# A change to a kernel

A Trainium2 kernel in raw Bass. Each change is traced through the code before it is run; then its result is given, and at the end why.

## The inputs

From the reference program:

~~~python
D_MODEL = 1024
BATCH = 1
SEQ = 512
DEPTH = 1
CHUNK = 64
HEAD_DIM = 64
D_A = 384
HEADS_A = D_A // HEAD_DIM
D_B = 256
HEADS_B = D_B // HEAD_DIM
D_C = 384
HEADS_C = D_C // HEAD_DIM
D_MIX = D_A + D_B + D_C
IN_COLS = 2 * D_A + 3 * D_B + 2 * D_C
CONV_A_WIDTH = 31
CONV_B_WIDTH = 3
SG_BLOCK = 128
PEER_HEADS = 8
D_KEY = 256
N_KEYS = 128
N_EXPERTS = N_KEYS * N_KEYS
TOPK = 16
PEER_BLOCK = 128
PLE_DIM = 256
EPS = 1e-6
D_MIX_2 = D_MODEL
SB_HEADS = 8
SB_HEAD_DIM = 64
SB_WIDTH = SB_HEADS * SB_HEAD_DIM
POOL_WINDOWS = (2, 4, 8, 16)
POOL_GROUPS = len(POOL_WINDOWS)
POOL_WIDTH = D_MIX_2 - SB_WIDTH
POOL_GROUP_DIM = POOL_WIDTH // POOL_GROUPS
IN_PROJ_COLS = 3 * SB_WIDTH + POOL_WIDTH
Q_BLOCK = 128
N_MEM = 256
MEM_HEADS = 4
MEM_HEAD_DIM = D_MODEL // MEM_HEADS
N_EXPERTS_2 = 32
TOP_K = 4
D_FF = D_MODEL
SWIGLU_LIMIT = 7.0
SWIGLU_ALPHA = 1.702
MOE_BLOCK = 128
RMS_EPS = 1e-5
_drawn_inputs = setup_inputs
def setup_inputs(seed=0):
    out = dict(first_inputs(seed))
    for name, value in second_inputs(seed + 1).items():
        if name != "x":
            out[name + "_2"] = value
    return out
def setup_inputs(seed=0):
    import zlib
    import numpy as np
    out = dict(_drawn_inputs(seed))
    spreads = {}
    factors = {'ln_c_b': 2.682,
     'g_mem_q_2': 2.695,
     'b_expert_in_2': 8.0,
     'b_expert_out_2': 8.0,
     'ln_a_b': 2.706,
     'g_ple': 2.695,
     'g_ffn': 3.083}
    for name, (base, spread) in spreads.items():
        noise = np.random.default_rng([zlib.crc32(name.encode()), seed]).standard_normal(out[name].shape)
        drawn = base * np.exp(spread * noise) if base else spread * noise
        out[name] = jnp.asarray(drawn.astype(out[name].dtype))
    for name, factor in factors.items():
        out[name] = (out[name] * factor).astype(out[name].dtype)
    return out
~~~

## The kernel

This version passes the check below. Parts that the changes do not touch are left out, as marked.

~~~python
from contextlib import ExitStack
import numpy as np
import concourse.bass as bass
from concourse import mybir
ALU = mybir.AluOpType
ACT = mybir.ActivationFunctionType
F32 = mybir.dt.float32
BF16 = mybir.dt.bfloat16
I32 = mybir.dt.int32
U32 = mybir.dt.uint32
AX = mybir.AxisListType.X
P = 128
S = 512
D = 1024
NT = S // P
KD = D // P
NC = 512
D_A, D_B, D_C = 384, 256, 384
TA, TB, TC = D_A // P, D_B // P, D_C // P
# ... lines 20 to 22 left out
HH = 16
PH = 8
NK = 128
TOPK = 16
# ... lines 27 to 30 left out
PADU = 16
# ... lines 32 to 34 left out
NE = 32
EK = 4
# ... lines 37 to 39 left out
NBP = 48
LEAST_LIVE = S * EK // P
GRP = 8
LOWEST = -3.0e38
# ... lines 44 to 50 stand in the diff
_Q = {}
_n = 0
for _name, _w in (("g_mix", KD), ("conv_a_w", TA * WA), ("conv_a_b", TA), ("ln_a_g", TA), ("ln_a_b", TA),
# ... lines 54 to 58 left out
def constants():
# ... lines 60 to 62 left out
    def put(name, a):
        o, w = _C[name]
        c[:, o:o + w] = a
    put("ident", p == m)
    put("lt", p < m)
    put("gt", p > m)
# ... lines 69 to 75 stand in the diff
    put("rcount", np.concatenate([1.0 / np.minimum(t + 1, w) for w in WINS])[None, :])
    put("eps", np.array([[EPS1, EPS2]]))
    return c
# ... lines 79 to 86 left out
def build(nc, t, out):
    ctx = ExitStack()
    with ctx:
        def sb(name, shape, dt=F32):
            return ctx.enter_context(nc.sbuf_tensor(name, shape, dt))
        def sem(name):
            return ctx.enter_context(nc.semaphore(name))
        wring = [sb(f"wring{i}", [P, KD * NC]) for i in range(4)]
        X = sb("work", [P, 4 * KD * NC])
        h = sb("h", [P, NT, D])
        aT = sb("aT", [P, KD, S])
        tok = sb("tok", [P, NT, D])
# ... lines 99 to 102 left out
        stat = sb("stat", [P, 64])
        bank = ctx.enter_context(nc.psum_tensor("banks", [P, 8, NC], F32))
        def const(name, lo=0, hi=None):
            o, w = _C[name]
            return cst[:, o + lo:o + (w if hi is None else hi)]
        def param(name, lo=0, hi=None):
            o, w = _Q[name]
# ... lines 110 to 116 stand in the diff
        act_done = sem("act_done")
        pool_done = sem("pool_done")
        first_in = sem("first_in")
        late_in = sem("late_in")
# ... lines 121 to 124 left out
        def steps(eng, labels):
            s = Steps(at[eng], labels)
            at[eng] = s.end()
            return s
        def cols(w, lo, n=NC, k=KD):
# ... lines 130 to 150 left out
        def dense(jobs, before_sp=None, after_dve=None):
            pe = steps("pe", range(len(jobs)))
            dv = steps("dve", [j for j, job in enumerate(jobs) if job[3] == "dve"])
            ac = steps("act", [j for j, job in enumerate(jobs) if job[3] == "act"])
# ... lines 155 to 161 left out
                def _(sp):
                    if before_sp:
                        before_sp(sp)
                    for c, j in last_of.items():
                        sp.wait_ge(pe_done, pe[j])
                        load_chunk(sp, c + 4)
                @block.tensor
                def _(eng):
                    seen = set()
                    for j, (c, mms, _, _, _, _) in enumerate(jobs):
                        if c not in seen:
                            wait_chunk(eng, c)
                            seen.add(c)
                        if j >= 8:
                            eng.wait_ge(*evacuated(j - 8))
                        for i, (dst, lhsT, rhs, start, stop) in enumerate(mms):
                            mm = nc.tensor.matmul(dst(j % 8), lhsT, rhs, start=start, stop=stop)
                        mm.then_inc(pe_done, 1)
# ... lines 180 to 188 left out
                def _(eng):
                    evacuate(eng, "dve", dv, dve_done)
                @block.scalar
                def _(eng):
                    evacuate(eng, "act", ac, act_done)
        def whole(n=NC, rows=P):
            return lambda b: bank[0:rows, b, 0:n]
        def t_job(c, col, src, n, who, evac, after=None, m=P):
# ... lines 197 to 200 left out
        def tok_job(c, col, n, src, tt, who, evac, after=None):
# ... lines 202 to 206 left out
        def normalise(src, ntt, eps_col, gain, dst, dstT, row=None, row_ap=None, sp_work=None):
            ac = steps("act", [("sq", i) for i in range(ntt)] + ["sd"] + [("out", k) for k in range(1, KD, 2)])
# ... lines 209 to 216 left out
                def _(sp):
                    if row_ap is not None:
                        sp.dma_start(grow[:, :], row_ap.to_broadcast([P, D])).then_inc(row_in, 16)
                    if sp_work:
                        sp_work(sp)
                @block.scalar
                def _(eng):
                    for i in range(ntt):
                        nc.scalar.activation(dst[:, i, :], src[:, i, :], ACT.Square,
                                             accum_out=ss[:, i:i + 1]).then_inc(act_done, 1)
                    eng.wait_ge(act_done, ac["sq", ntt - 1])
                    nc.scalar.activation(sd, ss, ACT.Sqrt, scale=1.0 / D,
                                         bias=const("eps", eps_col, eps_col + 1)).then_inc(act_done, 1)
                    for k in range(1, KD, 2):
                        eng.wait_ge(pe_done, pe[k])
                        g = 1.0 if gain is None else gain[:, k:k + 1]
                        nc.scalar.activation(dstT[:, k, 0:ntt * P], bank[:, k, 0:ntt * P], ACT.Copy,
                                             scale=g).then_inc(act_done, 1)
# ... lines 235 to 258 left out
                def _(eng):
                    for k in range(KD):
                        for i in range(ntt):
                            if k == 0:
                                eng.wait_ge(dve_done, dv["scale", i])
                            mm = nc.tensor.transpose(bank[:, k, i * P:(i + 1) * P], dst[:, i, k * P:(k + 1) * P], ident)
                        mm.then_inc(pe_done, 1)
        def final_norm(src, eps_col, row_ap, dst, junk, done_sp=None):
            ac = steps("act", [("sq", i) for i in range(NT)] + ["sd"])
# ... lines 268 to 273 left out
                def _(sp):
                    sp.dma_start(grow[:, :], row_ap.to_broadcast([P, D])).then_inc(row_in, 16)
                    if done_sp:
                        done_sp(sp, dv)
                @block.scalar
                def _(eng):
                    for i in range(NT):
                        nc.scalar.activation(junk[:, i, :], src[:, i, :], ACT.Square,
                                             accum_out=ss[:, i:i + 1]).then_inc(act_done, 1)
                    eng.wait_ge(act_done, ac["sq", NT - 1])
                    nc.scalar.activation(sd, ss, ACT.Sqrt, scale=1.0 / D,
                                         bias=const("eps", eps_col, eps_col + 1)).then_inc(act_done, 1)
                @block.vector
                def _(eng):
                    eng.wait_ge(act_done, ac["sd"])
                    nc.vector.reciprocal(rstd, sd).then_inc(dve_done, 1)
                    eng.wait_ge(dve_done, dv["rstd"])
                    eng.wait_ge(row_in, row_at)
                    for i in range(NT):
                        nc.vector.scalar_tensor_tensor(out=dst[:, i, :], in0=src[:, i, :], scalar=rstd[:, i:i + 1],
                                                       in1=grow[:, :], op0=ALU.mult, op1=ALU.mult).then_inc(dve_done, 1)
        def add_to_h(tt, lo, n=NC):
# ... lines 296 to 300 left out
        def region(lo, n):
            return X[:, lo:lo + n]
# ... lines 303 to 322 left out
        VAL, GATE, BG, CG, XB, U = 0, TA, 2 * TA, 2 * TA + TB, 2 * TA + 2 * TB, 2 * TA + 3 * TB
        with nc.Block() as block:
            @block.sync
            def _(sp):
                sp.dma_start(h[:, :, :], t["x"][0].rearrange("(t p) d -> p t d", p=P)).then_inc(first_in, 16)
                sp.dma_start(cst[:, :], t["consts"][:, :]).then_inc(first_in, 16)
                sp.dma_start(par[:, :], t["params"][:, :]).then_inc(first_in, 16)
                load_chunk(sp, 0)
                load_chunk(sp, 1)
                sp.dma_start(wsT[:, :, :], t["w_s_T"][:, :, :]).then_inc(late_in, 16)
                sp.dma_start(lnc[:, 0:D_C], t["ln_c_g"][0:1, :].to_broadcast([P, D_C])).then_inc(late_in, 16)
                sp.dma_start(lnc[:, D_C:2 * D_C], t["ln_c_b"][0:1, :].to_broadcast([P, D_C])).then_inc(late_in, 16)
                load_chunk(sp, 2)
                load_chunk(sp, 3)
                sp.wait_ge(first_in, 48)
# ... lines 338 to 347 left out
        VJ = 8 + NT - 1
        NJ = len(jobs)
# ... lines 350 to 353 left out
        def over(x, n):
            return x.rearrange("p (g o) -> p g o", o=1).to_broadcast([P, x.shape[1], n])
# ... lines 356 to 358 left out
        dv = steps("dve", [("pad", c) for c in range(TA)] + [("glu", c) for c in range(TA)]
                   + [x for k in range(WA) for x in V_LN.get(k, []) + [("tap", k, c) for c in range(TA)]]
                   + [("u1", i) for i in range(TC)] + [("u2", i) for i in range(TC)]
                   + [("am", c) for c in range(TA)] + [("ar", c) for c in range(TA)]
                   + [("as", c) for c in range(TA)])
        ac = steps("act", [x for j in range(NJ) for x in [("z", j)] + (["vsq"] if j == VJ + 1 else [])
# ... lines 365 to 367 left out
        po = steps("pool", ["ws", "pad"] + [("g", c) for c in range(TB)]
                   + [("t", k, c) for k in range(WB) for c in range(TB)]
                   + [("s", k, c) for k in range(1, WB) for c in range(TB)] + [("out", c) for c in range(TB)])
        with nc.Block() as block:
            @block.sync
            def _(sp):
                for c in range(5):
                    sp.wait_ge(pe_done, pe["z", max(j for j in range(NJ) if jobs[j][0] == c)])
                    load_chunk(sp, C_IN + c + 4)
# ... lines 377 to 468 left out
            def _(eng):
# ... lines 470 to 483 left out
                eng.wait_ge(act_done, ac["z", NJ - 1])
                eng.wait_ge(dve_done, dv["vb"])
                eng.wait_ge(pool_done, po["ws"])
# ... lines 487 to 498 left out
                for c in range(TA):
                    eng.wait_ge(act_done, ac["asq", c])
                    if c == 0:
                        eng.wait_ge(dve_done, dv["u1", TC - 1])
                        eng.wait_ge(dve_done, dv["am", TA - 1])
# ... lines 504 to 506 left out
            def _(eng):
                eng.wait_ge(late_in, mixer_at)
                eng.tensor_tensor(wsT[:, :, :], wsT[:, :, :],
                                  const("wsmask").rearrange("p (o i) -> p o i", o=1).to_broadcast([P, HC, P]),
                                  ALU.mult).then_inc(pool_done, 1)
                eng.memset(yb_in[:, :, 0:WB - 1], 0.0).then_inc(pool_done, 1)
                for c in range(TB):
                    eng.wait_ge(act_done, ac["z", made[XB + c]])
                    eng.tensor_tensor(yb_in[:, c, WB - 1:LB], zT[:, CG + c, :], zT[:, XB + c, :], ALU.mult).then_inc(pool_done, 1)
                eng.wait_ge(pool_done, po["g", TB - 1])
                dst = [zT[:, CG:CG + TB, :], zT[:, XB:XB + TB, :], yb_t]
                for k in range(WB):
                    for c in range(TB):
                        w = param("conv_b_w", c * WB + k, c * WB + k + 1)
                        eng.tensor_scalar(dst[k][:, c, :], yb_in[:, c, k:k + S], w, None, ALU.mult).then_inc(pool_done, 1)
                for k in range(1, WB):
                    for c in range(TB):
                        eng.wait_ge(pool_done, po["t", k, c] if k == 1 else po["s", k - 1, c])
                        if k > 1:
                            eng.wait_ge(pool_done, po["t", k, c])
                        eng.tensor_tensor(dst[0][:, c, :], dst[0][:, c, :], dst[k][:, c, :], ALU.add).then_inc(pool_done, 1)
                for c in range(TB):
# ... lines 529 to 545 stand in the diff
                for c in range(2):
                    sp.wait_ge(pe_done, pe["q", 4 * c + 3])
                    load_chunk(sp, C_Q + c + 4)
            @block.tensor
            def _(eng):
                eng.wait_ge(late_in, keys_at)
                for g in range(HH + 1):
                    if g < HH:
                        if g % 4 == 0:
                            wait_chunk(eng, C_Q + g // 4)
                        if g >= 4:
                            eng.wait_ge(act_done, ac["q", g - 4])
# ... lines 558 to 562 left out
                    if g:
                        s = g - 1
                        eng.wait_ge(act_done, ac["q", s])
# ... lines 566 to 572 left out
            def _(eng):
                for g in range(HH):
                    eng.wait_ge(pe_done, pe["q", g])
                    if g >= 4:
                        eng.wait_ge(pe_done, pe["s", g - 4])
                    nc.scalar.activation(qT[:, g % 4, :], bank[:, g % 4, :], ACT.Copy).then_inc(act_done, 1)
            @block.vector
            def _(eng):
                for g in range(HH):
# ... lines 582 to 593 stand in the diff
        cq = region(o + 1024, 2 * PH * TOPK).bitcast(U32)
        cf = region(o + 1280, 2 * PH * TOPK)
        ef = region(o + 1536, 2 * PH * TOPK)
        sm = region(o + 1792, 2 * PH)
        ce = region(o + 1808, PH * TOPK).rearrange("p (h k) -> p h k", h=PH)
        GK = PH * TOPK
        gates = sb("gates", [P, (NT + 1) * GK])
        eidx = sb("eidx", [P, (NT + 1) * GK], I32)
        top = sem("top_steps")
# ... lines 603 to 605 left out
        def top_program():
            prog = []
            def step(need, f):
# ... lines 609 to 625 stand in the diff
        c4 = cand.rearrange("p h (i j) -> p h i j", i=TOPK)
        for hd in range(PH):
            s = step(last, lambda hd=hd: nc.vector.tensor_tensor(
                c4[:, hd], kv4[:, hd, 0, :].rearrange("p (i o) -> p i o", o=1).to_broadcast([P, TOPK, TOPK]),
                kv4[:, hd, 1, :].rearrange("p (o j) -> p o j", o=1).to_broadcast([P, TOPK, TOPK]), ALU.add))
# ... lines 631 to 640 left out
        for half in range(2):
# ... lines 642 to 645 left out
            for hd in range(PH):
                s5 = step(s4, lambda half=half, hd=hd: nc.vector.tensor_tensor(
                    hot4[:, hd], hot4[:, hd],
                    kf4[:, hd, half, :].rearrange("p (o i) -> p o i", o=1).to_broadcast([P, TOPK, TOPK]), ALU.mult))
            s6 = step(s5, lambda half=half: nc.vector.tensor_reduce(ef[:, half * GK:(half + 1) * GK], hot3, AX, ALU.add))
        IDX = step(s6, None)
        SUB = step(lastc, lambda: nc.vector.tensor_tensor(
            ce, cv, cv[:, :, 0:1].to_broadcast([P, PH, TOPK]), ALU.subtract))
        s7 = step(SUB, lambda: nc.vector.tensor_reduce(sm[:, 0:PH], ce, AX, ALU.add))
# ... lines 655 to 662 stand in the diff
                    eng.wait_ge(top, need - (need > SUB))
                if n + 1 == first:
                    ins = nc.vector.tensor_copy(SW, X[:, bass.ds(tile * (HH * NK), HH * NK)]
                                                .rearrange("p (g k) -> p g k", g=HH))
# ... lines 667 to 676 left out
                ins.then_inc(differ if n + 1 == SUB else top, 1)
            eng.wait_ge(top, NSTEP - 1)
            eng.sem_clear(top)
            eng.sem_inc(picked, 1)
        def exponentials(eng, tile):
            eng.wait_ge(differ, tile + 1)
            nc.scalar.activation(ce, ce, ACT.Exp).then_inc(exps, 1)
# ... lines 684 to 690 stand in the diff
        slot = [wring[C_PE % 4 + j // 4][:, j % 4 * D:(j % 4 + 1) * D] for j in range(GRP)]
        assert (C_PG % 4, (C_PG + 1) % 4, C_PE % 4) == (3, 0, 1) and GRP == 8
        work = aT[:, :, :].rearrange("p k s -> p (k s)")
# ... lines 694 to 726 left out
        with nc.Block() as block:
            @block.gpsimd
            def _(eng):
                def gather(rows, tt, g, side, v):
                    ix = cur[:, side * GRP:(side + 1) * GRP]
                    eng.tensor_copy(ix, eidx[:, bass.ds(tt * GK + g * GRP, GRP)]).then_inc(cur_ready, 1)
                    eng.wait_ge(cur_ready, turn(tt, g, v) + 1)
                    eng.sem_inc(pool_turn, 1)
                    for j in range(GRP):
                        eng.wait_ge(slot_used[j], turn(tt, g, v) + 1)
                        eng.sem_inc(pool_turn, 1)
                        eng.indirect_dma_start(slot[j], None, rows, bass.IndirectOffsetOnAxis(ap=ix[:, j:j + 1], axis=0))\
                           .then_inc(row_in_slot[j], 16)
                with eng.Fori(0, NT) as tt:
                    eng.wait_ge(picked, tt + 1)
                    eng.sem_inc(pool_turn, 1)
# ... lines 743 to 820 left out
                        mm = nc.tensor.matmul(bank[:, n, :], const("zero"), tok[:, 0, n * NC:(n + 1) * NC],
                                              start=True, stop=False, skip_group_check=True)
# ... lines 823 to 849 left out
        dv = steps("dve", range(NT))
        with nc.Block() as block:
            @block.vector
            def _(eng):
                for tt in range(NT):
                    nc.vector.tensor_tensor(h[:, tt, :], h[:, tt, :], gsb[:, tt, :], ALU.add).then_inc(dve_done, 1)
# ... lines 856 to 887 left out
        ZBANK, ABANK, OBANK, GBANK = 0, 3, 6, 7
# ... lines 889 to 900 left out
        dvl = [("z", 0), ("sp", 0), ("mask", 0, 0), ("mask", 0, 1)]
# ... lines 902 to 916 left out
        dv = steps("dve", dvl + ["srec"] + [("sn", k) for k in range(4)])
        ac = steps("act", acl + [("sq", 3), "ssd"])
# ... lines 919 to 922 left out
        po = steps("pool", ["upad"] + pool_labels)
        with nc.Block() as block:
            @block.sync
            def _(sp):
                sp.dma_start(wpool, t["w_pool_2"][0].rearrange("g c e -> c g e")).then_inc(row_in, 16)
                for i in range(LEAST_LIVE, NBP, NT):
                    sp.dma_start(y_dram[i * P:(i + NT) * P, :].rearrange("(t p) d -> p t d", p=P), h[:, :, :])\
                      .then_inc(rows_filled, 16)
                sp.wait_ge(rows_filled, 16 * (NBP - LEAST_LIVE) // NT)
            @block.gpsimd
            def _(eng):
                eng.memset(uT[:, :, 0:PADU], 0.0).then_inc(pool_done, 1)
                prev = po["upad"]
                for g, win in enumerate(WINS):
                    src = uT[:, g, :]
                    step_ = 1
                    for i in range(nsum[g]):
                        dst = pl[i % 2]
                        lo = 2 * step_ - 1
# ... lines 942 to 945 left out
                        src = dst
                        step_ *= 2
                    dst = pooled[g]
# ... lines 949 to 956 left out
            def _(eng):
# ... lines 958 to 965 left out
                def sums_of(hd):
# ... lines 967 to 969 left out
                    for i in range(4):
                        for j in range(i, 4):
                            dst = zpart(ABANK, i)[:, (j - i) * P:]
# ... lines 973 to 987 left out
                        mm = nc.tensor.matmul(bank[:, b, :], const("ones"), sqs[k], start=k % 4 == 0, stop=k % 4 == 3)
# ... lines 989 to 1010 left out
            def _(eng):
# ... lines 1012 to 1028 left out
                def deviation(n, b, name):
# ... lines 1030 to 1032 left out
                    dst = v2[:, 0, :] if n == 0 else qk[:, 0, :]
# ... lines 1034 to 1120 left out
            def _(sp):
                sp.dma_start(mem[:, :, :], t["mem_2"][0].rearrange("(t p) d -> p t d", p=P)).then_inc(late_in, 16)
                sp.wait_ge(late_in, mem_at)
# ... lines 1124 to 1144 left out
        dv = steps("dve", [x for u in range(8) for x in (("max", u), ("neg", u))] + ["rec"]
                   + [("p", u) for u in range(8)] + [("t", k) for k in range(0, 8, 2)] + [("o", c) for c in range(0, 8, 2)])
        ac = steps("act", [("e", u, j) for u in range(8) for j in range(2)]
                   + [("t", k) for k in range(1, 8, 2)] + [("o", c) for c in range(1, 8, 2)])
        with nc.Block() as block:
# ... lines 1150 to 1180 left out
            def _(eng):
# ... lines 1182 to 1191 left out
                for u, (tt, half) in enumerate(units):
                    pr = prob[:, tt, 2 * half:2 * half + 2, :]
                    nc.vector.tensor_tensor(pr, pr, over(ri[:, 2 * u:2 * u + 2], NMEM), ALU.mult).then_inc(dve_done, 1)
# ... lines 1195 to 1201 left out
            def _(eng):
                for u, (tt, half) in enumerate(units):
                    eng.wait_ge(dve_done, dv["neg", u])
                    for j in range(2):
                        nc.scalar.activation(prob[:, tt, 2 * half + j, :], bank[:, u, j * NMEM:(j + 1) * NMEM], ACT.Exp,
                                             scale=SCALE, bias=nmx[:, 2 * u + j:2 * u + j + 1],
                                             accum_out=rs[:, 2 * u + j:2 * u + j + 1]).then_inc(act_done, 1)
                for k in range(1, 8, 2):
                    eng.wait_ge(pe_done, pe["t", k // TM, k % TM])
                    nc.scalar.activation(pTt[:, k // TM, k % TM, :], bank[:, k, :], ACT.Copy).then_inc(act_done, 1)
                for c in range(1, 8, 2):
                    eng.wait_ge(pe_done, pe["o", c])
                    nc.scalar.activation(mixT[:, c, :], bank[:, c, :], ACT.Copy).then_inc(act_done, 1)
# ... lines 1215 to 1223 left out
        r_at = at["late"]
        def router_loads(sp):
            sp.dma_start(wr[:, :, :], t["w_router_2"][0].rearrange("(k p) e -> p k e", p=P)).then_inc(late_in, 16)
            sp.dma_start(br[:, :], t["b_router_2"][0:1, :].to_broadcast([P, NE])).then_inc(late_in, 16)
            for i in range(3):
                sp.dma_start(bexp[i * NE:(i + 1) * NE, :], t["b_expert"][:, :]).then_inc(late_in, 16)
        normalise(h, NT, 1, None, tok, aT, row=grow, row_ap=t["g_ffn_2"][0:1, :], sp_work=router_loads)
        lg = region(o, NT * NE).rearrange("p (t e) -> p t e", t=NT)
        o += NT * NE
        tv = region(o, NT * 8).rearrange("p (t k) -> p t k", t=NT)
# ... lines 1234 to 1236 left out
        tf = region(o, NT * 8).rearrange("p (t k) -> p t k", t=NT)
        o += NT * 8
        oh = region(o, NT * EK * NE).rearrange("p (t k e) -> p t k e", t=NT, k=EK)
        o += NT * EK * NE
        oh2 = region(o, NT * EK * NE).rearrange("p (t k e) -> p t k e", t=NT, k=EK)
        o += NT * EK * NE
        M = region(o, NT * NE).rearrange("p (t e) -> p t e", t=NT)
        o += NT * NE
        R = region(o, NT * NE)
        o += NT * NE
        q4 = region(o, NT * NE)
# ... lines 1248 to 1259 stand in the diff
        o += NE
        bst = region(o, NE)
        o += NE
        cmpb = region(o, NBP * NE).rearrange("p (b e) -> p b e", b=NBP)
        o += NBP * NE
        bh = region(o, 3 * D // 2).bitcast(BF16)[0:3 * NE, :]
# ... lines 1266 to 1291 stand in the diff
        o = 2 * KD * NC
        xg = region(o, D)
        gsb_ = region(o + D, D)
# ... lines 1295 to 1323 left out
        def load_w1(sp, e, c):
            sp.dma_start(w1s[c], we1[bass.ds(e, 1), :, GU[c]:GU[c] + NC]
                         .rearrange("o (k p) n -> p (o k) n", p=P)).then_inc(w1_in[c], 16)
# ... lines 1327 to 1346 stand in the diff
                eng.wait_ge(late_in, r_at)
                for tt in range(NT):
                    for k in range(KD):
                        mm = nc.tensor.matmul(bank[:, 0, tt * NE:(tt + 1) * NE], aT[:, k, tt * P:(tt + 1) * P], wr[:, k, :],
# ... lines 1351 to 1363 stand in the diff
                eng.wait_ge(dve_done, dv["tsub"])
                nc.scalar.activation(tv[:, :, EK:2 * EK], tv[:, :, EK:2 * EK], ACT.Exp).then_inc(act_done, 1)
            @block.vector
            def _(eng):
                eng.wait_ge(late_in, r_at)
                eng.wait_ge(pe_done, pe["lg"])
                nc.vector.tensor_tensor(lg, bank[:, 0, 0:NT * NE].rearrange("p (t e) -> p t e", t=NT),
                                        over_t(br[:, :]), ALU.add).then_inc(dve_done, 1)
                eng.wait_ge(dve_done, dv["lg"])
                for i in range(NT):
                    nc.vector.max(tv[:, i, :], lg[:, i, :]).then_inc(dve_done, 1)
                for i in range(NT):
                    eng.wait_ge(dve_done, dv["mx", i])
# ... lines 1377 to 1391 stand in the diff
                eng.wait_ge(dve_done, dv["oh", NT - 1])
                nc.vector.tensor_reduce(M, oh.rearrange("p t k e -> p t e k"), AX, ALU.add).then_inc(dve_done, 1)
                eng.wait_ge(pe_done, pe["cnt"])
                cnt = bank[:, 2, 0:NE]
                nc.vector.tensor_scalar(nb, cnt, 0.0, None, ALU.is_gt).then_inc(dve_done, 1)
                prev, a, b = "nb0", nb, nb2
                for j in range(1, 4):
# ... lines 1399 to 1401 left out
                    prev, a, b = f"nb{j}", b, a
                eng.wait_ge(dve_done, dv["nb3"])
                nc.vector.tensor_tensor_scan(out=bend, data0=const("ones", 0, NE), data1=a, initial=0.0,
                                             op0=ALU.mult, op1=ALU.add).then_inc(dve_done, 1)
                eng.wait_ge(dve_done, dv["bend"])
# ... lines 1407 to 1413 stand in the diff
                nc.vector.tensor_scalar(blkf[:, :], blkf[:, :], float(NE - 1), None, ALU.min).then_inc(dve_done, 1)
                eng.wait_ge(dve_done, dv["blkm"])
                nc.vector.tensor_copy(blki[:, :], blkf[:, :]).then_inc(dve_done, 1)
                nc.vector.tensor_copy(R, bank[:, 1, 0:NT * NE]).then_inc(dve_done, 1)
                eng.wait_ge(dve_done, dv["R"])
                nc.vector.tensor_scalar(q4, R, float(P), None, ALU.is_ge).then_inc(dve_done, 1)
                eng.wait_ge(dve_done, dv["q1"])
                nc.vector.tensor_scalar(tq, R, float(2 * P), None, ALU.is_ge).then_inc(dve_done, 1)
                eng.wait_ge(dve_done, dv["q2"])
                nc.vector.tensor_tensor(q4, q4, tq, ALU.add).then_inc(dve_done, 1)
                eng.wait_ge(dve_done, dv["q2a"])
                nc.vector.tensor_scalar(tq, R, float(3 * P), None, ALU.is_ge).then_inc(dve_done, 1)
                eng.wait_ge(dve_done, dv["q3"])
                nc.vector.tensor_tensor(q4, q4, tq, ALU.add).then_inc(dve_done, 1)
                eng.wait_ge(dve_done, dv["q3a"])
                nc.vector.scalar_tensor_tensor(out=R, in0=q4, scalar=float(-P), in1=R, op0=ALU.mult, op1=ALU.add)\
                  .then_inc(dve_done, 1)
# ... lines 1431 to 1472 stand in the diff
                with eng.If(b + ahead < n):
                    body(b)
                with eng.Else():
                    eng.nop()
            return n
        with nc.Block() as block:
# ... lines 1479 to 1493 left out
            def _(eng):
                def gather(col, turn):
                    eng.tensor_copy(curs, slots[:, col]).then_inc(curs_ready, 1)
                    eng.wait_ge(curs_ready, turn)
                    eng.sem_inc(pool_turn, 1)
# ... lines 1499 to 1501 left out
                def body(b):
                    eng.wait_ge(x_t, b * 2 + 2)
                    eng.sem_inc(pool_turn, 1)
# ... lines 1505 to 1585 left out
            def _(eng):
# ... lines 1587 to 1589 left out
                    nc.vector.tensor_scalar(ohb, cst[0:3 * NE, _C["emod"][0]:_C["emod"][0] + P],
                                            blkf[0:3 * NE, col], None, ALU.is_equal).then_inc(oh_ready, 1)
# ... lines 1592 to 1596 left out
                def body(b):
                    for half in range(2):
                        lo, hi = half * NC, (half + 1) * NC
# ... lines 1600 to 1618 left out
        dv = steps("dve", [(k, tt) for k in range(EK) for tt in range(NT)])
        with nc.Block() as block:
            @block.gpsimd
            def _(eng):
                for n in range(NT * EK):
                    k, tt = n // NT, n % NT
                    if n >= 8:
                        eng.wait_ge(dve_done, dv[(n - 8) // NT, (n - 8) % NT])
                    eng.indirect_dma_start(got[n % 8], None, y_dram,
                                           bass.IndirectOffsetOnAxis(ap=srow[:, tt * EK + k:tt * EK + k + 1], axis=0))\
                       .then_inc(got_in[n % 8], 16)
            @block.vector
            def _(eng):
                for n in range(NT * EK):
                    k, tt = n // NT, n % NT
                    eng.wait_ge(got_in[n % 8], 16 * (n // 8 + 1))
                    if k:
                        eng.wait_ge(dve_done, dv[k - 1, tt])
                    nc.vector.scalar_tensor_tensor(out=h[:, tt, :], in0=got[n % 8], scalar=gk[:, tt * EK + k:tt * EK + k + 1],
                                                   in1=h[:, tt, :], op0=ALU.mult, op1=ALU.add).then_inc(dve_done, 1)
# ... lines 1639 to 1681 left out
~~~

## The check

Each version is built for the chip and then run in the instruction-level simulator with its race detector on. The run must end, and the outputs must be finite and agree with the reference within bounds. A version can fail by a data race, a semaphore race, a deadlock, NaN or inf, wrong values, a read of memory that it has not written, or a refusal by the build. The simulator fills memory that was never written with NaN and refuses most reads of bytes that still belong to an earlier tile. The race detector takes semaphore waits and drains, with what follows from them, as order. Queue order serves between TensorE's matmuls and transposes, except in the row-tile case below; on another engine it does not order a compute instruction's write after an earlier compute instruction's read, whatever the distance. It also counts as data races, when nothing orders them, two engines on one PSUM bank and 32-partition quadrant, reads included; two matmuls from different row tiles of one tiling mode into one bank and quadrant; and two Pool instructions in which different Q7 cores both read or both write the same 16 partitions, the cores being counted from each operand's start partition. A wait on an engine's compute instruction covers its earlier compute instructions. Most reads of SBUF or PSUM bytes last written under another tensor's name are refused, padding included.

## Change 1, to the kernel above

~~~diff
--- before.py
+++ after.py
@@ -44,7 +44,7 @@
 _C = {}
 _n = 0
 for _name, _w in (("ident", P), ("lt", P), ("gt", P), ("ones", P), ("bones", P), ("wsmask", P),
-                  ("iota", NBP), ("tok", NT), ("emod", P), ("rcount", 4 * PADU), ("zero", P), ("eps", 2)):
+                  ("iota", P), ("tok", NT), ("emod", P), ("rcount", 4 * PADU), ("zero", P), ("eps", 2)):
     _C[_name] = (_n, _w)
     _n += _w
 NCONST = _n
@@ -69,7 +69,7 @@
     put("ones", 1.0)
     put("bones", (p // HD == m // HD) / HD)
     put("wsmask", p // HD <= m // HD)
-    put("iota", np.arange(NBP)[None, :])
+    put("iota", m)
     put("tok", p + P * np.arange(NT)[None, :])
     put("emod", p % NE + 0 * m)
     t = np.arange(PADU)
@@ -110,7 +110,6 @@
             return par[:, o + lo:o + (w if hi is None else hi)]
         ident = const("ident")
         xn_dram = nc.dram_tensor("ffn_rows", (S, D), F32).ap()
-        tokmap_dram = nc.dram_tensor("slot_tokens", (P * NBP, 1), I32).ap()
         y_dram = nc.dram_tensor("expert_rows", (NBP * P, D), F32).ap()
         pe_done = sem("pe_done")
         dve_done = sem("dve_done")
@@ -529,17 +528,27 @@
                     eng.wait_ge(pool_done, po["s", WB - 1, c])
                     eng.tensor_tensor(mixT[:, TA + c, :], dst[0][:, c, :], zT[:, BG + c, :], ALU.mult).then_inc(pool_done, 1)
         project_into_h(C_OUT, mixT)
-        SC0 = 0
         scores = region(0, NT * HH * NK).rearrange("p (t g k) -> p t g k", t=NT, g=HH)
-        qT = region(8192, 4 * S).rearrange("p (c s) -> p c s", c=4)
+        qT = region(12288, 4 * S).rearrange("p (c s) -> p c s", c=4)
         keysT = region(10240, HH * NK).rearrange("p (g k) -> p g k", g=HH)
         at["late"] += 16
         keys_at = at["late"]
         normalise(h, NT, 0, None, tok, aT, row=grow, row_ap=t["g_ffn"][0:1, :],
                   sp_work=lambda sp: sp.dma_start(keysT[:, :, :], t["sub_keys_T"][:, :, :]).then_inc(late_in, 16))
+        SW = region(NT * HH * NK, HH * NK).rearrange("p (g k) -> p g k", g=HH)
+        o = 14336
+        kv = region(o, HH * TOPK).rearrange("p (g k) -> p g k", g=HH)
+        ki = region(o + 256, HH * TOPK).bitcast(U32).rearrange("p (g k) -> p g k", g=HH)
+        def best_steps(src, v, i):
+            return [lambda: nc.vector.max(v[:, 0:8], src),
+                    lambda: nc.vector.max_index(i[:, 0:8], v[:, 0:8], src),
+                    lambda: nc.vector.match_replace(src, v[:, 0:8], src, LOWEST),
+                    lambda: nc.vector.max(v[:, 8:16], src),
+                    lambda: nc.vector.max_index(i[:, 8:16], v[:, 8:16], src)]
+        NBEST = 5
         pe = steps("pe", [x for g in range(HH + 1) for x in ([("q", g)] if g < HH else []) + ([("s", g - 1)] if g else [])])
         ac = steps("act", [("q", g) for g in range(HH)])
-        dv = steps("dve", [("s", g) for g in range(HH)])
+        dv = steps("dve", [x for g in range(HH) for x in [("s", g), ("sw", g)] + [("best", g, i) for i in range(NBEST)]])
         with nc.Block() as block:
             @block.sync
             def _(sp):
@@ -582,12 +591,14 @@
                     eng.wait_ge(pe_done, pe["s", g])
                     nc.vector.tensor_copy(scores[:, :, g, :], bank[:, 4 + g % 4, :].rearrange("p (t k) -> p t k", t=NT))\
                       .then_inc(dve_done, 1)
-        SW = region(NT * HH * NK, HH * NK).rearrange("p (g k) -> p g k", g=HH)
+                    eng.wait_ge(dve_done, dv["s", g])
+                    nc.vector.tensor_copy(SW[:, g, :], scores[:, 0, g, :]).then_inc(dve_done, 1)
+                    for i, f in enumerate(best_steps(SW[:, g, :], kv[:, g, :], ki[:, g, :])):
+                        eng.wait_ge(dve_done, dv["best", g, i - 1] if i else dv["sw", g])
+                        f().then_inc(dve_done, 1)
         cand = region(10240, PH * TOPK * TOPK).rearrange("p (h c) -> p h c", h=PH)
         hot = region(12288, PH * TOPK * TOPK)
         o = 14336
-        kv = region(o, HH * TOPK).rearrange("p (g k) -> p g k", g=HH)
-        ki = region(o + 256, HH * TOPK).bitcast(U32).rearrange("p (g k) -> p g k", g=HH)
         kf = region(o + 512, HH * TOPK).rearrange("p (g k) -> p g k", g=HH)
         cv = region(o + 768, PH * TOPK).rearrange("p (h k) -> p h k", h=PH)
         ci = region(o + 896, PH * TOPK).bitcast(U32)
@@ -609,17 +620,16 @@
                 prog.append((need, f))
                 return len(prog)
             def best(src, v, i, pre):
-                a = step(pre, lambda: nc.vector.max(v[:, 0:8], src))
-                b = step(a, lambda: nc.vector.max_index(i[:, 0:8], v[:, 0:8], src))
-                c = step(b, lambda: nc.vector.match_replace(src, v[:, 0:8], src, LOWEST))
-                d = step(c, lambda: nc.vector.max(v[:, 8:16], src))
-                return step(d, lambda: nc.vector.max_index(i[:, 8:16], v[:, 8:16], src))
+                for f in best_steps(src, v, i):
+                    pre = step(pre, f)
+                return pre
             return prog, step, best
         prog, step, best = top_program()
         first = step(0, None)
         last = first
         for g in range(HH):
             last = best(SW[:, g, :], kv[:, g, :], ki[:, g, :], first)
+        HALVES = last
         a = step(last, lambda: nc.vector.tensor_copy(kf, ki))
         kv4 = kv.rearrange("p (h two) k -> p h two k", two=2)
         kf4 = kf.rearrange("p (h two) k -> p h two k", two=2)
@@ -655,8 +665,12 @@
         s8 = step(s7, lambda: nc.vector.reciprocal(sm[:, PH:2 * PH], sm[:, 0:PH]))
         GAT = step(s8, None)
         NSTEP = len(prog)
-        def pick_best(eng, tile):
+        def pick_best(eng, tile, done=0):
+            if done:
+                eng.sem_inc(top, done)
             for n, (need, f) in enumerate(prog):
+                if n < done:
+                    continue
                 if n + 1 == s7:
                     eng.wait_ge(exps, tile + 1)
                 elif need:
@@ -684,7 +698,7 @@
         with nc.Block() as block:
             @block.vector
             def _(eng):
-                pick_best(eng, 0)
+                pick_best(eng, 0, done=HALVES)
             @block.scalar
             def _(eng):
                 exponentials(eng, 0)
@@ -1248,12 +1262,13 @@
         o += NT * NE
         tq = region(o, NT * NE)
         o += NT * NE
-        am = region(o, NT * NE)
-        o += NT * NE
-        ay = region(o, NT * NE)
-        o += NT * NE
+        rowhot = region(o, NT * EK * P).rearrange("p (c r) -> p c r", c=NT * EK)
+        o += NT * EK * P
+        blkhot = region(o, NT * EK * NBP).rearrange("p (c b) -> p c b", c=NT * EK)
+        o += NT * EK * NBP
         nb = region(o, NE)
         o += NE
+        gsum = stat[:, 32:32 + 2 * NT]
         nb2 = region(o, NE)
         o += NE
         bend = region(o, NE)
@@ -1266,26 +1281,22 @@
         o += 3 * D // 2
         assert o <= 4 * KD * NC
         gk = sb("gk", [P, NT * EK])
-        smap = sb("smap", [P, NT * EK], I32)
         srow = sb("srow", [P, NT * EK], I32)
         blkf = sb("blkf", [P, NBP])
         blki = sb("blki", [P, NBP], I32)
         live = sb("live", [P, 1], I32)
-        tki = sb("tki", [P, NT], I32)
         slots = sb("slots", [P, NBP], I32)
         b3 = sb("b3", [3 * NE, 3 * D], BF16)
-        zero_i = slots
-        def bc(x, shape):
-            return x.to_broadcast(shape)
         dvl = ["lg"] + [("mx", i) for i in range(NT)] + [("ix", i) for i in range(NT)] + ["tf", "tsub"]
-        dvl += ["esum", "erec", "gk"] + [("oh", i) for i in range(NT)] + ["M"]
+        dvl += [("oh", i) for i in range(NT)] + ["M"]
         dvl += ["nb0", "nb1", "nb2", "nb3", "bend", "bst", "live", "cmp", "blkf", "blkm", "blki"]
-        dvl += ["R", "q1", "q2", "q2a", "q3", "q3a", "p", "bq", "am", "ay"]
-        dvl += ["selm", "fmap", "smap", "sely", "frow", "srow", "tki", "zero"]
-        dvl += ["hi", "r1", "mid", "r2", "lo", "midc"]
+        dvl += ["R", "q1", "q2", "q2a", "q3", "q3a", "p", "bq"]
+        dvl += ["selr", "row", "rowhot", "selq", "blk", "blkeq", "blkhot", "frow", "srow"]
+        dvl += ["esum", "erec", "gk", "slots"]
         dv = steps("dve", dvl)
         ac = steps("act", ["exp"])
-        pe = steps("pe", ["lg", "rank", "cnt"])
+        pe = steps("pe", ["lg", "cnt", "rank", "slots"])
+        po = steps("pool", ["hi", "r1", "mid", "r2", "lo", "midc"])
         ws = [wring[i][:, :] for i in range(4)] + [region(0, KD * NC), region(KD * NC, KD * NC)]
         w1s = [w.rearrange("p (k n) -> p k n", k=KD) for w in ws[0:4]]
         w2s = [w.rearrange("p (k n) -> p k n", k=4) for w in ws[4:6]]
@@ -1327,20 +1338,15 @@
         def load_w2(sp, e, c):
             sp.dma_start(w2s[c], we2[bass.ds(e, 1), c * NC:(c + 1) * NC, :]
                          .rearrange("o (k p) n -> p (o k) n", p=P)).then_inc(w2_in[c], 16)
-        map_zero, map_set, rows_out, map_in = sem("map_zero"), sem("map_set"), sem("rows_out"), sem("map_in")
+        rows_out = sem("rows_out")
         with nc.Block() as block:
             @block.sync
             def _(sp):
                 sp.dma_start(xn_dram.rearrange("(t p) d -> p t d", p=P), tok[:, :, :]).then_inc(rows_out, 16)
-                sp.wait_ge(dve_done, dv["zero"])
-                sp.dma_start(tokmap_dram.rearrange("(p b) o -> p (b o)", p=P), zero_i[:, :]).then_inc(map_zero, 16)
                 sp.wait_ge(dve_done, dv["blki"])
                 e = sp.value_load(blki[0:1, 0:1], min_val=0, max_val=NE - 1)
                 for c in range(4):
                     load_w1(sp, e, c)
-                sp.wait_ge(map_set, 16 * NT * EK)
-                sp.dma_start(slots[:, :], tokmap_dram.rearrange("(p b) o -> p (b o)", p=P)).then_inc(map_in, 16)
-                sp.wait_ge(map_in, 16)
                 sp.wait_ge(rows_out, 16)
             @block.tensor
             def _(eng):
@@ -1351,13 +1357,18 @@
                                               start=k == 0, stop=k == KD - 1)
                 mm.then_inc(pe_done, 1)
                 eng.wait_ge(dve_done, dv["M"])
+                for j in range(NT):
+                    mm = nc.tensor.matmul(bank[:, 2, 0:NE], const("ones"), M[:, j, :], start=j == 0, stop=j == NT - 1)
+                mm.then_inc(pe_done, 1)
                 for tt in range(NT):
                     for j in range(tt + 1):
                         mm = nc.tensor.matmul(bank[:, 1, tt * NE:(tt + 1) * NE], const("lt") if j == tt else const("ones"),
                                               M[:, j, :], start=j == 0, stop=j == tt)
                 mm.then_inc(pe_done, 1)
-                for j in range(NT):
-                    mm = nc.tensor.matmul(bank[:, 2, 0:NE], const("ones"), M[:, j, :], start=j == 0, stop=j == NT - 1)
+                eng.wait_ge(dve_done, dv["blkhot"])
+                for c in range(NT * EK):
+                    mm = nc.tensor.matmul(bank[:, 3, 0:NBP], rowhot[:, c, :], blkhot[:, c, :], start=c == 0,
+                                          stop=c == NT * EK - 1)
                 mm.then_inc(pe_done, 1)
             @block.scalar
             def _(eng):
@@ -1377,15 +1388,8 @@
                     nc.vector.max_index(ti[:, i, :], tv[:, i, :], lg[:, i, :]).then_inc(dve_done, 1)
                 eng.wait_ge(dve_done, dv["ix", NT - 1])
                 nc.vector.tensor_copy(tf, ti).then_inc(dve_done, 1)
-                nc.vector.tensor_tensor(tv[:, :, EK:2 * EK], tv[:, :, 0:EK], bc(tv[:, :, 0:1], [P, NT, EK]), ALU.subtract)\
+                nc.vector.tensor_tensor(tv[:, :, EK:2 * EK], tv[:, :, 0:EK], tv[:, :, 0:1].to_broadcast([P, NT, EK]), ALU.subtract)\
                   .then_inc(dve_done, 1)
-                eng.wait_ge(act_done, ac["exp"])
-                nc.vector.tensor_reduce(nb[:, 0:NT], tv[:, :, EK:2 * EK], AX, ALU.add).then_inc(dve_done, 1)
-                eng.wait_ge(dve_done, dv["esum"])
-                nc.vector.reciprocal(nb[:, 4:4 + NT], nb[:, 0:NT]).then_inc(dve_done, 1)
-                eng.wait_ge(dve_done, dv["erec"])
-                nc.vector.tensor_tensor(gk[:, :].rearrange("p (t k) -> p t k", t=NT), tv[:, :, EK:2 * EK],
-                                        over(nb[:, 4:4 + NT], EK), ALU.mult).then_inc(dve_done, 1)
                 for i in range(NT):
                     nc.vector.tensor_tensor(oh[:, i, :, :], over(tf[:, i, 0:EK], NE),
                                             over_t(const("iota", 0, NE)), ALU.is_equal).then_inc(dve_done, 1)
@@ -1407,7 +1411,7 @@
                 nc.vector.tensor_tensor(bst, bend, a, ALU.subtract).then_inc(dve_done, 1)
                 nc.vector.tensor_copy(live[:, :], bend[:, NE - 1:NE]).then_inc(dve_done, 1)
                 nc.vector.tensor_tensor(cmpb, bend.rearrange("p (o e) -> p o e", o=1).to_broadcast([P, NBP, NE]),
-                                        over(const("iota"), NE), ALU.is_le).then_inc(dve_done, 1)
+                                        over(const("iota", 0, NBP), NE), ALU.is_le).then_inc(dve_done, 1)
                 eng.wait_ge(dve_done, dv["cmp"])
                 nc.vector.tensor_reduce(blkf[:, :], cmpb, AX, ALU.add).then_inc(dve_done, 1)
                 eng.wait_ge(dve_done, dv["blkf"])
@@ -1431,42 +1435,49 @@
                 nc.vector.tensor_tensor(q4.rearrange("p (t e) -> p t e", t=NT), q4.rearrange("p (t e) -> p t e", t=NT),
                                         over_t(bst), ALU.add).then_inc(dve_done, 1)
                 eng.wait_ge(dve_done, dv["bq"])
-                nc.vector.scalar_tensor_tensor(out=am, in0=R, scalar=float(NBP), in1=q4, op0=ALU.mult, op1=ALU.add)\
-                  .then_inc(dve_done, 1)
-                nc.vector.scalar_tensor_tensor(out=ay, in0=q4, scalar=float(P), in1=R, op0=ALU.mult, op1=ALU.add)\
-                  .then_inc(dve_done, 1)
-                eng.wait_ge(dve_done, dv["ay"])
-                for src, dst, n, (l1, l2) in ((am, smap, 0, ("selm", "fmap")), (ay, srow, 1, ("sely", "frow"))):
+                rsel, qsel, frow = stat[:, 0:16], stat[:, 16:32], stat[:, 40:56]
+                for src, dst, l1, l2 in ((R, rsel, "selr", "row"), (q4, qsel, "selq", "blk")):
                     s3 = src.rearrange("p (t o e) -> p t o e", t=NT, o=1).to_broadcast([P, NT, EK, NE])
-                    if n:
-                        eng.wait_ge(dve_done, dv["fmap"])
                     nc.vector.tensor_tensor(oh2, oh, s3, ALU.mult).then_inc(dve_done, 1)
                     eng.wait_ge(dve_done, dv[l1])
-                    f = stat[:, n * 16:(n + 1) * 16]
-                    nc.vector.tensor_reduce(f, oh2.rearrange("p t k e -> p (t k) e"), AX, ALU.add).then_inc(dve_done, 1)
+                    nc.vector.tensor_reduce(dst, oh2.rearrange("p t k e -> p (t k) e"), AX, ALU.add).then_inc(dve_done, 1)
                     eng.wait_ge(dve_done, dv[l2])
-                    nc.vector.tensor_copy(dst[:, :], f).then_inc(dve_done, 1)
-                nc.vector.tensor_copy(tki[:, :], const("tok")).then_inc(dve_done, 1)
-                nc.vector.memset(zero_i[:, :], 0).then_inc(dve_done, 1)
+                    if l2 == "row":
+                        nc.vector.tensor_tensor(rowhot, const("iota").rearrange("p (o r) -> p o r", o=1)
+                                                .to_broadcast([P, NT * EK, P]), over(dst, P), ALU.is_equal).then_inc(dve_done, 1)
+                    else:
+                        nc.vector.tensor_tensor(blkhot, const("iota", 0, NBP).rearrange("p (o r) -> p o r", o=1)
+                                                .to_broadcast([P, NT * EK, NBP]), over(dst, NBP), ALU.is_equal).then_inc(dve_done, 1)
+                eng.wait_ge(dve_done, dv["blkeq"])
+                bh4 = blkhot.rearrange("p (t k) b -> p t (k b)", t=NT)
+                nc.vector.tensor_tensor(bh4, bh4, over(const("tok"), EK * NBP), ALU.mult).then_inc(dve_done, 1)
+                nc.vector.scalar_tensor_tensor(out=frow, in0=qsel, scalar=float(P), in1=rsel, op0=ALU.mult, op1=ALU.add)\
+                  .then_inc(dve_done, 1)
+                eng.wait_ge(dve_done, dv["frow"])
+                nc.vector.tensor_copy(srow[:, :], frow).then_inc(dve_done, 1)
+                eng.wait_ge(act_done, ac["exp"])
+                nc.vector.tensor_reduce(gsum[:, 0:NT], tv[:, :, EK:2 * EK], AX, ALU.add).then_inc(dve_done, 1)
+                eng.wait_ge(dve_done, dv["esum"])
+                nc.vector.reciprocal(gsum[:, NT:2 * NT], gsum[:, 0:NT]).then_inc(dve_done, 1)
+                eng.wait_ge(dve_done, dv["erec"])
+                nc.vector.tensor_tensor(gk[:, :].rearrange("p (t k) -> p t k", t=NT), tv[:, :, EK:2 * EK],
+                                        over(gsum[:, NT:2 * NT], EK), ALU.mult).then_inc(dve_done, 1)
+                eng.wait_ge(pe_done, pe["slots"])
+                nc.vector.tensor_copy(slots[:, :], bank[:, 3, 0:NBP]).then_inc(dve_done, 1)
+            @block.gpsimd
+            def _(eng):
                 B = bexp
-                nc.vector.tensor_copy(b3[:, :], B).then_inc(dve_done, 1)
-                eng.wait_ge(dve_done, dv["hi"])
-                nc.vector.tensor_tensor(B, B, b3[:, :], ALU.subtract).then_inc(dve_done, 1)
-                eng.wait_ge(dve_done, dv["r1"])
-                nc.vector.tensor_copy(bh, B).then_inc(dve_done, 1)
-                eng.wait_ge(dve_done, dv["mid"])
-                nc.vector.tensor_tensor(B, B, bh, ALU.subtract).then_inc(dve_done, 1)
-                eng.wait_ge(dve_done, dv["r2"])
-                nc.vector.tensor_copy(b3[2 * NE:3 * NE, :], B[2 * NE:3 * NE, :]).then_inc(dve_done, 1)
-                nc.vector.tensor_copy(b3[NE:2 * NE, :], bh[NE:2 * NE, :]).then_inc(dve_done, 1)
-            @block.gpsimd
-            def _(eng):
-                eng.wait_ge(map_zero, 16)
-                eng.wait_ge(dve_done, dv["zero"])
-                for j in range(NT * EK):
-                    eng.indirect_dma_start(tokmap_dram, bass.IndirectOffsetOnAxis(ap=smap[:, j:j + 1], axis=0),
-                                           tki[:, j // EK:j // EK + 1], None).then_inc(map_set, 16)
-                eng.wait_ge(map_set, 16 * NT * EK)
+                eng.wait_ge(late_in, r_at)
+                eng.tensor_copy(b3[:, :], B).then_inc(pool_done, 1)
+                eng.wait_ge(pool_done, po["hi"])
+                eng.tensor_tensor(B, B, b3[:, :], ALU.subtract).then_inc(pool_done, 1)
+                eng.wait_ge(pool_done, po["r1"])
+                eng.tensor_copy(bh, B).then_inc(pool_done, 1)
+                eng.wait_ge(pool_done, po["mid"])
+                eng.tensor_tensor(B, B, bh, ALU.subtract).then_inc(pool_done, 1)
+                eng.wait_ge(pool_done, po["r2"])
+                eng.tensor_copy(b3[2 * NE:3 * NE, :], B[2 * NE:3 * NE, :]).then_inc(pool_done, 1)
+                eng.tensor_copy(b3[NE:2 * NE, :], bh[NE:2 * NE, :]).then_inc(pool_done, 1)
         def each_block(eng, body, ahead=0):
             n = eng.value_load(live[0:1, 0:1], min_val=1, max_val=NBLK)
             with eng.Fori(0, NBLK - ahead) as b:
~~~

### Trace

1. Hunks in order.
- `iota` grows from `NBP` = 48 to `P` = 128 columns and is filled with `m`.
- `tokmap_dram` is removed.
- `qT` moves from word 8192 to 12288 of `X`.
- `SW`, `kv`, `ki` are defined earlier; `dv` gains `("sw", g)` and five `("best", g, i)` per `g`.
- The score block copies `scores[:, 0, g, :]` to `SW` and runs `best_steps`.
- `best` reuses `best_steps`; `pick_best(eng, 0, done=HALVES)` skips steps and adds `done` to `top`.
- `am`, `ay` give way to `rowhot`, `blkhot`; `gsum` lies in `stat`.
- `smap`, `tki`, `zero_i` and the `map_*` semaphores go; the labels are reordered.
- PE: `cnt` before `rank`, new `slots` matmuls into bank 3.
- VectorE: the `esum`/`erec`/`gk` block moves from before `oh` to the end.
- New `rowhot`, `blkhot`, `frow`, `slots` code; the bias split moves to GpSimd.

2. Layout of the score block, in words: `scores` 0..8192, `SW` 8192..10240, `keysT` 10240..12288, `qT` 12288..14336, `kv` 14336..14592, `ki` 14592..14848. Does `SW` hit `qT`? The move of `qT` closes that; all six are disjoint. `hot` reuses 12288 only in a later block.

3. Score loop. For g = 0 the labels run s = 1, sw = 2, best 3..7 above the base; g = 15 ends at 112. The `SW` copy follows `wait_ge(dve_done, dv["s", g])`. Each best step follows a wait on its predecessor, so `match_replace` is ordered after `max_index`. The PE wait for reusing bank `4 + g % 4` is left out; the label `("s", g)` still exists and names the same copy. No fault shows here.

4. `pick_best` with `done`. `first` = 1 and 16 × 5 steps give `HALVES` = 81. `sem_inc(top, 81)` stands in for steps 1..81. Step 82, `tensor_copy(kf, ki)`, needs 81 and passes at once; its data was written in the previous block. Could the sequencer increment mix with engine increments? It comes before any instruction of this block on that queue, and every later count is 81 plus completions, as before. The final `wait_ge(top, NSTEP - 1)` sees the same total. The original tile 0 also copied tile 0's scores into `SW`, so the values match.

5. Space and constants. `rowhot` takes 16 × 128 = 2048 words and `blkhot` 16 × 48 = 768, against 256 freed. The starting `o` is left out, so `assert o <= 4 * KD * NC` cannot be summed. `const("iota", 0, NE)` and `const("iota", 0, NBP)` still give 0..31 and 0..47. In `stat`: `rsel` 0..16, `qsel` 16..32, `gsum` 32..40, `frow` 40..56, all under 64 and disjoint.

6. Waits that leave with the moved block. The block held `wait_ge(act_done, ac["exp"])`, `wait_ge(dve_done, dv["esum"])` and `wait_ge(dve_done, dv["erec"])`. After the change VectorE issues:
`eng.wait_ge(dve_done, dv["ix", NT - 1])`, `nc.vector.tensor_copy(tf, ti)`, the `tsub` subtract, then `tensor_tensor(oh[:, i, :, :], over(tf[:, i, 0:EK], NE), ...)`.
Counts above the base: lg 1, mx 2..5, ix 6..9, tf 10, tsub 11, oh 12..15. The `oh` instruction with i = 0 reads `tf[:, 0, 0:4]`, which instruction 10 writes.

7. Is that read ordered after the write? The last wait VectorE passes is for count 9, which covers the `max_index` instructions and not `tf`. Before the change, the wait on `dv["esum"]` was count 12 and covered `tf`; the `exp` wait covered it too, since ScalarE waits on `dv["tsub"]`. Both now stand at the end of the block. The loop lines printed between `tsub` and `wait_ge(dve_done, dv["oh", NT - 1])` contain no wait. The check names semaphore waits and drains as order, and grants queue order to TensorE. The Trainium skill, "VectorE: DVE Perf Modes", states that a same-engine read-after-write needs a semaphore; it also measured that one intervening VectorE op removed the stale read, and `tsub` is such an op. That is a timing observation on silicon, not a wait or a drain. The write of `tf` and its read by `oh` i = 0..3 are unordered for the race detector on every schedule.

8. PSUM banks in the router block. `cnt` (bank 2) now increments first, `rank` (bank 1) second. VectorE waits `pe["cnt"]` and reads bank 2 while PE writes bank 1; the banks differ. Later it runs `nc.vector.tensor_copy(R, bank[:, 1, 0:NT * NE])`. What orders this after the `rank` matmuls? Formerly `cnt` was the last PE increment, so `wait_ge(pe_done, pe["cnt"])` covered `rank`. Now `pe["cnt"]` = 2 and `pe["rank"]` = 3 above the base. The lines before the copy are `wait_ge(dve_done, dv["blkm"])` and the `blki` copy; the diff adds no wait on `pe["rank"]`. Lines 1399 to 1401 are left out. On the printed lines the read of bank 1 is unordered with ten matmuls writing it: a second data race, on PSUM.

9. Selection loop. Trip one: `selr` follows the wait on `bq`, which covers `p` and `oh`; `row` waits `selr`; `rowhot` waits `row`. Trip two rewrites `oh2` after the wait on `row`, which closes the write-after-read. `blkhot` waits `blkeq`. `frow` reads `qsel` and `rsel`, both covered by the wait on `blk`. The issue order matches `dvl`, through `esum`, `erec`, `gk`, `slots`.

10. Slots matmul. PE waits `dv["blkhot"]`, which covers the earlier `rowhot`. Sixteen matmuls with `start=c == 0` give out[r, b] = the token placed at row r of block b, and 0 where none is, like the old zeroed map. Tokens reach 511, exact in fp32. VectorE reads bank 3 after `pe["slots"]`. No cycle forms: `blkhot` depends only on `cnt`.

11. GpSimd split. It waits `late_in` for `r_at` before reading `bexp`, and each step waits on the one before, up to `r2`. The last two copies have no wait between them. One starts at partition 64 and one at 32, each spanning 32 partitions. Counted from each start, cores 0 and 1 write `b3` partitions 64..95 and 32..63; no 16 partitions are shared. Against `hi`, which wrote partitions 64..79 through core 4, the chain of waits gives order. All operands are in SBUF, legal for GpSimd.

12. Weighing. Two faults stand on the printed lines. The read of `tf` by the `oh` loop is met first and has no wait on any schedule. The read of bank 1 without `pe["rank"]` follows and would be reported as a race as well, should the first pass unnoticed; an unwritten read there is the less likely report. The build is expected to accept the kernel, and the run is expected to stop on a data race in the router block.

Verdict before the run: it fails with a data race (chance of passing: 4 in 100).

### Result

The version failed with a data race.

~~~text
RaceCondition: Single-core race (core 0)
READ(work) without proper synchronization with prior op WRITE(work) which is DVE instruction #1688, but this READ is only synchronized with DVE instructions through #1687.
Prior Instruction I-5112 : DVE TensorCopy wait:S[dve_done]>=476 out=[dt.float32@work_set+3552:[[16384, 128], [1, 32]]] in=[dt.uint32@work_set+3520:[[16384, 128], [1, 32]]]  update:S[dve_done]++1
Current Instruction I-5114 : DVE TensorTensor out=[dt.float32@work_set+3584:[[16384, 128], [1, 128]]] in=[dt.float32@work_set+3552:[[16384, 128], [1, 4], [0, 32]], dt.float32@cst_set+768:[[1222, 128], [0, 4], [1, 32]]] op=AluOpType.is_equal  update:S[dve_done]++1
~~~

## Trying a fix

Steps 6 and 7 found it: I-5112, DVE instruction #1688, is the `tf` copy writing `work`+3552; I-5114 is the first `oh` read, synchronized only through #1687. The moved block took the covering wait away. Step 8's missing `rank` wait is mended too.

~~~diff
--- before.py
+++ after.py
@@ -1391,4 +1391,5 @@
                 nc.vector.tensor_tensor(tv[:, :, EK:2 * EK], tv[:, :, 0:EK], tv[:, :, 0:1].to_broadcast([P, NT, EK]), ALU.subtract)\
                   .then_inc(dve_done, 1)
+                eng.wait_ge(dve_done, dv["tf"])
                 for i in range(NT):
                     nc.vector.tensor_tensor(oh[:, i, :, :], over(tf[:, i, 0:EK], NE),
@@ -1419,4 +1420,5 @@
                 eng.wait_ge(dve_done, dv["blkm"])
                 nc.vector.tensor_copy(blki[:, :], blkf[:, :]).then_inc(dve_done, 1)
+                eng.wait_ge(pe_done, pe["rank"])
                 nc.vector.tensor_copy(R, bank[:, 1, 0:NT * NE]).then_inc(dve_done, 1)
                 eng.wait_ge(dve_done, dv["R"])
~~~

The wait on `tf` orders all four `oh` reads after the copy, and the wait on `rank` orders the `R` copy after the last bank 1 matmul. Neither adds an increment, so the counts stand. No cycle forms: `rank` needs only `M`, which is issued earlier. The remaining risk is a fault further on that the first race hid, such as in the slots matmuls or the GpSimd split; a pass is likely. Chance of passing: 86 in 100.

The patched version passed the check.

The pass confirms that the wait on `tf` closes the reported race, and it orders no more than that read needs. The wait on `rank` closes, on the printed lines, the gap left by the swapped increments, which is a different slip from the moved wait; no run reported that race or tested this wait alone, so its need is not proven by a run. It orders the `R` copy only after the matmuls whose results it reads, and keeps the change whole. The patched version was not run on a chip.

## Why change 1 failed

By the check, semaphore waits and drains give order on VectorE, and an instruction in between does not. The waits on `exp` and `esum` gave that order before the change.

For the chip, the Trainium skill, "VectorE: DVE Perf Modes", calls a same-engine read-after-write unsafe without a semaphore, yet measured that one intervening op removed the stale read; harm from the `tf` read is unsettled.

The trace in hindsight. Steps 6 and 7 decided it: the last wait at count 9, `tf` at 10, `oh` from 12. One clause of step 10 is false for the data: `blkhot` does not depend only on `cnt`, since `qsel` comes from `q4` and `R`, which is copied from the `rank` matmuls in bank 1. Its conclusion stands, because PE issues `rank` before it waits on `dv["blkhot"]`, so no cycle forms. Steps 3, 5 and 8 rested partly on left-out lines. The build settles the space assert of step 5. The patched version passed with the score loop and the GpSimd split unchanged, which settles steps 3 and 11 for the checker.

To carry over. When a block of instructions moves to another place in an engine's queue, list the waits that leave with it and find, for each later read or write that they ordered, a remaining wait or drain that orders it after the earlier accesses it conflicts with, or queue order where that serves, as between TensorE instructions. When two increments of one semaphore swap order, recheck every read and write that relied on the wait on the later label to cover both.
